# A change to a kernel

A Trainium2 kernel in Tile. Each change is traced through the code before it is run; then its result is given, and at the end why.

## The inputs

From the reference program:

~~~python
D_MODEL = 1024
BATCH = 1
SEQ = 1024
DEPTH = 2
CHUNK = 64
Q_BLOCK = 128
A_WIDTH = D_MODEL // 2
CONV_WIDTH = 31
B_WIDTH = D_MODEL // 2
LRU_BLOCKS = 8
LRU_BLOCK_DIM = B_WIDTH // LRU_BLOCKS
LRU_CONV_WIDTH = 4
LRU_C = 8.0
IN_WIDTH = 2 * A_WIDTH + 2 * B_WIDTH
DIFF_HEADS = D_MODEL // 128
DIFF_HEAD_DIM = 64
DIFF_V_DIM = 2 * DIFF_HEAD_DIM
QK_WIDTH = DIFF_HEADS * 2 * DIFF_HEAD_DIM
V_WIDTH = DIFF_HEADS * DIFF_V_DIM
ROPE_THETA = 10000.0
D_FF = ((8 * D_MODEL // 3 + 255) // 256) * 256
LN_EPS = 1e-5
DN_ALPHA = (2 * DEPTH) ** 0.25
DN_BETA = (8 * DEPTH) ** -0.25
N_EVEN = (DEPTH + 1) // 2
N_ODD = DEPTH // 2
NEG_INF = -1e30
DEPTH_2 = 1
N_MLSTM_HEADS = 4
MLSTM_WIDTH = D_MODEL // 2
V_HEAD_DIM = MLSTM_WIDTH // N_MLSTM_HEADS
QK_HEAD_DIM = V_HEAD_DIM // 2
QK_WIDTH_2 = N_MLSTM_HEADS * QK_HEAD_DIM
N_GATES = 4 * N_MLSTM_HEADS
CHUNK_2 = 128
N_FOURIER_GROUPS = 4
FOURIER_WIDTH = D_MODEL - MLSTM_WIDTH
FOURIER_GROUP_DIM = FOURIER_WIDTH // N_FOURIER_GROUPS
def setup_inputs(seed=0):
    out = dict(first_inputs(seed))
    for name, value in second_inputs(seed + 1).items():
        if name != "x":
            out[name + "_2"] = value
    return out
def setup_inputs(seed=0):
    import zlib
    import numpy as np
    out = dict(_drawn_inputs(seed))
    spreads = {}
    factors = {'even_cnorm_b': 3.012, 'even_b_a': 33.071, 'even_b_x': 8.0, 'odd_subln_g': 3.354}
    for name, (base, spread) in spreads.items():
        noise = np.random.default_rng([zlib.crc32(name.encode()), seed]).standard_normal(out[name].shape)
        drawn = base * np.exp(spread * noise) if base else spread * noise
        out[name] = __import__('jax').numpy.asarray(drawn.astype(out[name].dtype))
    for name, factor in factors.items():
        out[name] = (out[name] * factor).astype(out[name].dtype)
    return out
~~~

## The kernel

This version passes the check below. Parts that the changes do not touch are left out, as marked.

~~~python
import math
from contextlib import ExitStack
import numpy as np
import concourse.bass as bass
import concourse.tile as tile
from concourse import mybir
from concourse.masks import make_identity
F32 = mybir.dt.float32
F32R = mybir.dt.float32r
BF16 = mybir.dt.bfloat16
AF = mybir.ActivationFunctionType
ALU = mybir.AluOpType
AX = mybir.AxisListType
P = 128
S = 1024
D = 1024
KT = D // P
NTT = S // P
# ... lines 19 to 22 left out
LAMBDA_INIT = 0.8 - 0.6 * math.exp(-0.3)
NF1 = 2816 // P
NF2 = 4096 // P
NEG = -1.0e30
EARLY = (1, 1, 2, 2)
WD = {4: (0, 1, 1, 1, 1, 0, 0, 0), 6: (0, 1, 1, 1, 1, 1, 1, 0), 8: (1, 1, 1, 1, 1, 1, 1, 1)}
PARTS1 = ((8, "x"), (4, "u"), (4, "x"), (6, "u"))
PARTS2 = ((8, "x"), (6, "u"), (8, "x"), (6, "u"), (4, "x"))
L2 = 2
DV = 1
LEAD = 2
VU = ()
PK = 1
HM, HS, TQ, QO = 0, 2, 4, (0, 0, 0, 0, 0, 1, 1, 2)
LQ, QF = 5, (0, 0, 0, 0, 1, 1, 1, 1)
HT, HN, FT = (7,), (7,), 2
WS = 2
EV, AB = 1, 1
GC, GA = ((1,), (2, 3)), ((), (), (), ((0, 0),), ((1, 0), (0, 1)), ())
W0P, WOP, WQP, WVP = (), (), (), ()
ZU = 2
GR = ((8,), (9,), (10,), (4,), (5,), (6, 7, 11))
SG, SW, SH = 3, 9, 1
# ... lines 46 to 53 stand in the diff
NC1 = 0
EY = 2
W0 = 0
HA = 1
FF = (2, 2, 2, 2, 2, 2, 1, 1, 2, 1, 1, 2, 1, 1, 2, 1)
FW = (0, 0, 0, 0, 0, 0, 1, 1, 1, 1, 1, 1, 1, 1, 0, 0)
FE = (2, 2, 1, 1, 1, 0, 1, 0, 1, 0, 1, 0, 1, 0, 1, 1)
AF0, AS = 8, (0, 0, 0)
ME, MO = (0, 1, 2), (1, 0, 2)
NMV, N2 = 0, 1
LE, LO = 2, 2
LV, LF, TV, TF = 6, 4, 5, 3
COLS = {}
_n = 0
for _name, _w in (
    ("b_in", 16), ("conv_w", 124), ("conv_b", 4), ("cnorm_g", 4), ("cnorm_b", 4),
    ("lconv_w", 16), ("lconv_b", 4), ("b_a", 4), ("b_x", 4), ("lam", 4),
    ("subln_g", 1), ("b_ff1", 32), ("norm_w", 4), ("lqk", 4),
    ("b_ada", 32), ("mix_g0", 8), ("mix_b0", 8), ("ffn_g0", 8), ("ffn_b0", 8), ("mix_g1", 8),
    ("mix_b1", 8),
):
    COLS[_name] = _n
    _n += _w
NCOL = _n
ROWS = ["mix_g0", "mix_b0", "ffn_g0", "ffn_b0", "mix_g1", "mix_b1", "ffn_g1", "ffn_b1",
        "ln1_g", "ln1_b", "ln2_g", "ln2_b", "b_ff2", "b_gate", "c"] + [f"ada{m}" for m in range(6)]
# ... lines 80 to 83 left out
class Feat:
    def __init__(self, net):
        self.net, self.halves = net, [None, None]
    def __getitem__(self, h):
        if self.halves[h] is None:
            self.halves[h] = self.net.x16("xh"), self.net.x16("xl")
# ... lines 90 to 93 left out
class Blocks:
    def __init__(self, net):
        self.net, self.f, self.pairs, self.single = net, {}, {}, {}
    def pair(self, n):
        if n not in self.pairs:
            self.pairs[n] = self.net.x16("bh"), self.net.x16("bl")
        return self.pairs[n]
    def one(self, n):
        if n not in self.single:
            self.single[n] = [[self.net.u("bs", (P, 2, H512), F32R) for _ in range(2)] for _ in range(2)]
# ... lines 104 to 109 left out
    def put_one(self, n, j, src):
        hi, lo = self.one(n)
        for a in range(2):
            self.net.split(hi[a][:, :, blk(j)], lo[a][:, :, blk(j)], src[:, 2 * a:2 * a + 2, :])
    def put(self, i, f):
        self.f[i] = f
        if i < 4:
            hi, lo = self.pair("B")
            self.net.split(hi[:, :, blk(i)], lo[:, :, blk(i)], f)
        else:
            self.put_one("B22", i - 4, f[:, 4:8, :])
    def sums(self, i):
        j, v = i - 4, self.net.nc.vector
        r, l = self.f.pop(i), self.f.pop(j)
        ta, tb = (self.net.u("ts", (P, 2, 4, P)) for _ in range(2))
# ... lines 125 to 130 left out
        self.net.split(hi[:, :, blk(j)], lo[:, :, blk(j)], t8)
        self.put_one("T3", j, tb[:, 0])
        self.put_one("T4", j, tb[:, 1])
class Net:
    def __init__(self, ctx, tc, A):
# ... lines 136 to 139 left out
        self.cst = pool("cst", 1)
# ... lines 141 to 147 left out
        self.dram = pool("dr", 1, space=bass.MemoryType.DRAM)
        nc = self.nc
        self.ident = self.cst.tile([P, P], F32, name="ident")
        make_identity(nc, self.ident)
        self.col = self.cst.tile([P, NCOL], F32, name="col")
        nc.sync.dma_start(self.col, A["cols"])
        self.ones = self.cst.tile([P, P], F32, name="ones")
        nc.gpsimd.memset(self.ones, 1.0)
        self.mhalf = self.cst.tile([P, 8], F32, name="mhalf")
# ... lines 157 to 163 left out
    def u(self, name, shape=(P, D), dt=F32):
        return self.up.tile(list(shape), dt, tag="u", name=self.name(name))
    def x16(self, name, shape=(P, KT, H512), dt=F32R):
# ... lines 167 to 173 left out
    def pb(self, name):
        return self.psb.tile([P, D], F32, tag="b", name=self.name(name))
    def split(self, hi, lo, src, pool=False):
        self.nc.scalar.copy(hi, src)
        (self.nc.gpsimd if pool else self.nc.vector).tensor_sub(lo, src, hi.bitcast(F32))
    def raw(self, src, shape=(P, D)):
        r = self.rp.tile(list(shape), F32, tag="raw", name=self.name("raw"))
        self.nc.sync.dma_start(r, src)
        return r
    def wpair(self, r, shape=(P, D), up=False, pool=False):
# ... lines 184 to 190 left out
    def weight(self, src, shape=(P, KT, P), up=False, pool=False):
        return self.wpair(self.raw(src, shape), shape, up, pool)
# ... lines 193 to 197 left out
    def feat_steps(self, out, w, x, h):
        for k in range(KT):
            self.mm3(out, (w[0][:, k, :], w[1][:, k, :]),
                     (x[h][0][:, k, :], x[h][1][:, k, :]), k == 0, k == KT - 1)
            if k % 2:
                yield
# ... lines 204 to 206 left out
    def gb(self, g, b):
        t = []
        for n in (g, b):
            r = ROWS.index(n)
            t.append(self.u("gb"))
            self.nc.sync.dma_start(t[-1], self.A["rows"][r:r + 1, :].to_broadcast([P, D]))
# ... lines 213 to 217 left out
    def stats(self, t, n):
        nc = self.nc
        parts = (n + H512 - 1) // H512
        st = self.mp.tile([P, parts, 6], F32, tag=f"bn{parts}", name=self.name("st"), bufs=6)
        for j in range(parts):
# ... lines 223 to 231 left out
    def ln_stats(self, t):
        a = self.sums.pop(id(t), None)
        if a is None:
            mv, rs = self.stats(t, D)
# ... lines 236 to 238 left out
        nm, sq, rs = self.small("nm", 1), self.small("sq", 1), self.small("rs", 1)
        (nc.vector if NMV else nc.gpsimd).tensor_scalar(nm, a, -1.0 / D, None, op0=ALU.mult)
        junk = self.mp.tile([P, D], BF16, tag="t512", name=self.name("junk"), bufs=3)
        nc.scalar.activation(junk, t, AF.Square, bias=nm, accum_out=sq)
        self.rsqrt(rs, sq, 1.0 / D, EPS)
        self.moments[id(t)] = nm, rs, -1.0
    def ln_apply(self, t, gb=None, eng=None, out=None, acc=False, on_dve=False):
        nc = self.nc
        o = t if out is None else out
        mu, rs, sign = self.moments.pop(id(t))
        if gb is not None and eng is None:
# ... lines 250 to 252 left out
        elif on_dve:
            nc.vector.tensor_scalar(o, t, mu, rs, op0=ALU.subtract if sign > 0 else ALU.add, op1=ALU.mult)
        else:
            nm = self.small("nm", 1)
            nc.gpsimd.tensor_scalar(nm, mu, -sign, rs, op0=ALU.mult, op1=ALU.mult)
            nc.scalar.activation(o, t, AF.Identity, bias=nm, scale=rs)
            if gb is not None:
                eng[0].tensor_mul(o, o, gb[0])
                eng[1].tensor_add(o, o, gb[1])
    def pipe(self, stages, tiles=range(NTT)):
        n = len(tiles)
        for t in range(n + max(lag for lag, _ in stages)):
            for lag, f in stages:
                if 0 <= t - lag < n:
                    f(tiles[t - lag])
    def to_feat(self, t, i, x, g=None, b=None, nd=4, small=False):
        nc = self.nc
        if small:
            ps = [self.pa("tr") for _ in range(2)]
            pk = [ps[k // 4][:, blk(k % 4)] for k in range(KT)]
        else:
            p = self.pb("tr")
            pk = [p[:, blk(k)] for k in range(KT)]
        for k in range(KT):
            nc.tensor.transpose(pk[k], t[:, blk(k)], self.ident)
        if isinstance(x, Blocks):
            f = self.u("f", (P, KT, P))
            if g is None:
                for a in range(2):
                    src = ps[a] if small else p[:, half(a)]
                    nc.scalar.copy(f[:, 4 * a:4 * a + 4, :], src.rearrange("p (k t) -> p k t", k=4))
        elif g is not None:
            f = self.u("f", (P, KT, P))
        if g is not None:
            for k in range(KT):
# ... lines 288 to 293 left out
        elif not isinstance(x, Blocks):
# ... lines 295 to 300 left out
            f = p.rearrange("p (k t) -> p k t", k=KT)
# ... lines 302 to 306 left out
    def cols(self, name, n=KT):
        k = COLS[name]
        return self.col[:, k:k + n]
    def load_w_out(self, src, k0, pool=()):
        w = self.x16("woh", (P, 4, D)), self.x16("wol", (P, 4, D))
        for k in range(4):
            r = self.raw(src[:, k0 + k, :])
# ... lines 314 to 351 left out
    def mixer_even(self, xr, xn, start):
# ... lines 353 to 356 left out
        for h in range(2):
            r = self.rp.tile([P, KT, P], F32, tag="raw", name=self.name("raw"))
            w0.append([self.wp.tile([P, KT, P], F32R, tag="w", name=self.name("w0")) for _ in range(2)])
            for k in range(0, KT, 2):
# ... lines 361 to 381 left out
        ca = self.cst.tile([P, 8], F32, name="ca")
# ... lines 383 to 395 left out
        def a_proj(c):
# ... lines 397 to 402 left out
            if c > 0:
                proj(4 + c, gate)
                yield
                proj(c, val)
                return
            yield
# ... lines 409 to 452 left out
        def g_steps(cs):
            ws = [self.weight(A["w_in0"][8 + c], pool=8 + c in W0P) for c in cs]
            gs = [self.u("gel") for c in cs]
            for h in range(2):
                for c, w, g in zip(cs, ws, gs):
# ... lines 458 to 465 left out
                    yield
        def run(g):
            for _ in g:
                pass
        run(a_proj(0))
        conv(0, 0)
        for c in range(4):
# ... lines 473 to 478 left out
            run(g)
# ... lines 480 to 525 left out
        done = set()
        def once(f):
            def g(i):
                if (f, i) not in done:
                    done.add((f, i))
# ... lines 531 to 542 left out
        self.pipe(pre + [(2, prod_ab), (2, lambda i: prod_b(i + 4)), (3, norm)], range(4))
# ... lines 544 to 546 left out
        self.pipe(pre + [(0, lambda i: feat(i - 4)), (LE, prod_a), (LE + ME[0], more), (LE + ME[1], more),
                         (LE + ME[2], more), (LE + 1, norm), (LE + 2, feat), (LE + 3, more), (LE + 3, xn.sums)],
                  range(4, 8))
    def mixer_end(self, xr, xn, layer):
        def norm(i):
            self.ln_stats(xr[i])
            self.ln_apply(xr[i], on_dve=True)
            self.spill_x(layer, i, xr[i])
        def feat(i):
            self.to_feat(xr[i], i, xn, self.cols(f"mix_g{layer}"), self.cols(f"mix_b{layer}"), NDB[i], TSM)
# ... lines 557 to 564 left out
    def prepare(self, s0, s1, first=True, rest=True):
        nc, o = self.nc, {}
        shape = (P, KT, P)
# ... lines 568 to 596 left out
        return p
    def corner2(self, o, x, p, finish):
        self.term(p, o["A12"], x, "B21", False, True)
        finish(0, 0, p)
    def product(self, o, x, keep, finish, sum22, early):
        nc = self.nc
        if not early:
            px = self.corner(o, x, keep)
        py = self.pa("wy")
        self.term(py, o["S2"], x, "T2", True, True)
        nc.vector.tensor_add(py, py, keep)
        u2 = self.tmp("u2")
        nc.scalar.copy(u2, py)
        pz = self.pa("wz")
        self.term(pz, o["S1"], x, "T1", True, True)
        p5 = self.tmp("p5")
        nc.scalar.copy(p5, pz)
        nc.vector.tensor_add(pz, pz, u2)
        if not early:
            self.corner2(o, x, px, finish)
        self.term(py, o["S3"], x, "T3", False, True)
        sum22(py, p5)
        self.term(pz, o["S4"], x, "B22", False, True)
# ... lines 620 to 626 stand in the diff
        hd = [self.dram.tile([n, P, S], F32, name=self.name("hd")) for n, _ in parts]
        part_of = lambda f: max(j for j in range(len(parts)) if edges[j] <= f)
        ctx, kept = {}, {}
        def keep(q, m):
            n = q * nm + m
            if n // 2 not in kept:
                kept[n // 2] = self.u("keep", (P, 2, H512))
            return kept[n // 2][:, n % 2, :]
        def dst(q, i, h):
            c = ctx.setdefault(q, {})
            if i not in c:
                c[i] = self.u("g")
            return c[i][:, half(h)]
        def finisher(q, m):
            def finish(i, h, p):
                f, d = 2 * q + i, dst(q, i, h)
                done(m, f, d, p)
                if m == nm - 1:
                    j = part_of(f)
                    nc.sync.dma_start(hd[j][f - edges[j], :, half(h)], d)
            def sum22(py, p5):
                if m == 0:
                    c = dst(q, 1, 1)
# ... lines 650 to 654 left out
        order = [(q, m) for q in range(npair) for m in range(nm)]
        shares, begun, started = iter(EARLY), [], set()
# ... lines 657 to 659 left out
        def start():
            for _ in range(next(shares)):
                q, m = order[len(started)]
                started.add((q, m))
                o = self.prepare(src(2 * q, m), None, rest=False)
# ... lines 665 to 669 left out
        yield start
        def steps(n):
            if side is not None:
                for _ in range(n):
                    next(side, None)
        def prep(n):
            q, m = order[n]
            return self.prepare(src(2 * q, m), src(2 * q + 1, m), first=(q, m) not in started)
        def weights(j):
            n, kind = parts[j]
            out = ws[j] = []
            for f in range(edges[j], edges[j + 1]):
                r = down_weight(f)
                if kind == "u":
                    out.append(self.wpair(r, up=True))
                    yield
                    continue
                if (f - edges[j]) % 2 == 0:
                    t = self.x16("wd", (P, 4, D))
                e = 2 * ((f - edges[j]) % 2)
                self.split(t[:, e, :], t[:, e + 1, :], r)
                out.append((t[:, e, :], t[:, e + 1, :]))
                yield
        ws = {}
        o = prep(0)
        while begun:
            finish_first()
        for n, (q, m) in enumerate(order):
            nxt = prep(n + 1) if n + 1 < len(order) else None
            finish, sum22 = finisher(q, m)
            if nxt is None:
                for _ in weights(0):
                    pass
            self.product(o, x, keep(q, m), finish, sum22, (q, m) in started)
            if m == nm - 1:
                ctx.pop(q)
            if n % 2:
                kept.pop(n // 2)
            o = nxt
            steps(SD[n % 2])
        def tokens(j, i):
            n, hs = parts[j][0], []
            for a in range(0, n, 4):
                e = min(n, a + 4)
                shape = (P, 2, e - a, P)
                if add_half is None and j == len(parts) - 1:
                    t = self.rp.tile(list(shape), F32R, tag="raw", name=self.name("ht"))
                else:
                    t = self.wp.tile(list(shape), F32R, tag="w", name=self.name("ht"))
                raw = t[:, 1].bitcast(F32)
                nc.sync.dma_start(raw, hd[j][a:e, :, blk(i)].rearrange("f p t -> p f t"))
                self.split(t[:, 0], t[:, 1], raw)
                hs += [(t[:, 0, b, :], t[:, 1, b, :]) for b in range(e - a)]
            return hs
        todo = [(j, i) for j in range(len(parts)) for i in range(NTT)]
        hs = {}
        def ahead(n):
            if n < len(todo) and todo[n] not in hs:
                hs[todo[n]] = tokens(*todo[n])
        def before(j, i):
            n = NTT * j + i
            ahead(n)
            ahead(n + 1)
            if j == 0:
                load(i)
            return hs.pop((j, i)), ws[j]
        for j in range(len(parts) - 1):
            coming = weights(j + 1)
            for i in range(NTT):
                h, w = before(j, i)
                add(i, self.down_tile(i, h, w), j == 0, False)
                for _ in range(WD[parts[j + 1][0]][i]):
                    next(coming, None)
                steps(SDN[j])
            for _ in coming:
                pass
            ws.pop(j)
        last = len(parts) - 1
        if side is not None:
            for _ in side:
                pass
        def down(i):
            h, w = before(last, i)
            if add_half is not None and i in HT:
                for a in range(2):
                    p = self.pa("dn")
                    for j, l in enumerate(h):
                        self.mm3(p, l, [t[:, half(a)] for t in w[j]], j == 0, j == len(h) - 1)
# ... lines 758 to 764 stand in the diff
        wgu, wdn = A[f"w_gu{layer}"], A[f"w_dn{layer}"]
        st = {}
        def done(m, f, d, p):
            if m == 0:
                nc.scalar.activation(d, p, AF.Silu)
            else:
                nc.vector.tensor_mul(d, d, p)
        def load(i):
            if i == 0:
                st["gb"] = self.gb(f"mix_g{layer}", f"mix_b{layer}")
            xr.append(self.u("xr"))
            nc.sync.dma_start(xr[i], self.xs[layer][blk(i), :])
            nc.vector.tensor_mul(xr[i], xr[i], st["gb"][0])
            nc.vector.tensor_add(xr[i], xr[i], st["gb"][1])
        def add(i, p, first, last):
# ... lines 780 to 786 stand in the diff
        self.nc.sync.dma_start(self.xs[layer][blk(i), :], t)
    def tail(self, xr, g, b, after):
        st = {}
        x = Feat(self)
        self.qk0n = 0
        def norm(i):
            self.ln_stats(xr[i])
            self.ln_apply(xr[i], on_dve=True)
        def feat(i):
            if i == 0:
                st["gb"] = self.gb(g, b)
            self.to_feat(xr[i], i, x, self.cols(g), self.cols(b), small=TS0)
            self.nc.vector.tensor_mul(xr[i], xr[i], st["gb"][0])
            self.nc.vector.tensor_add(xr[i], xr[i], st["gb"][1])
        def fill(i):
            for _ in range(QO[i]):
                next(self.qk0)
                self.qk0n += 1
        return [(TV, lambda i: after(i, x)), (TQ, fill), (TF, feat), (1, norm)], x
    def odd_start(self):
        nc, A = self.nc, self.A
        self.spill = self.dram.tile([S, D], F32, name="spill")
        c0 = COLS["lqk"]
# ... lines 810 to 819 left out
        self.nlam = self.cst.tile([P, 1], F32, name="nlam")
# ... lines 821 to 825 left out
    def v_tile(self, x, w, v, i):
        p = self.pa("pv")
        for k in range(KT):
            self.mm3(p[:, :256], x.rows(k, i),
                     (w[k // 4][0][:, k % 4, :], w[k // 4][1][:, k % 4, :]), k == 0, k == KT - 1)
            if k % 4 == 3:
                yield
# ... lines 833 to 844 left out
    def mixer_odd(self, x, xr, xn, start):
        nc, A = self.nc, self.A
        od = self.dram.tile([S, D], F32, name="od")
        qkt, vt, ohs, rope = {}, {}, {}, []
        def qk(hd):
# ... lines 850 to 852 left out
            qkt[hd] = sq, hh, kl
            if hd == 0:
# ... lines 855 to 860 left out
            if hd in (7, HM):
                order.sort(key=lambda e: e[1])
            for which, h in order:
                if which not in ws:
                    ws[which] = self.weight(A["w_qk"][2 * hd + which], pool=which in WQP)
# ... lines 866 to 868 left out
                yield from self.feat_steps(p, w, x, h)
# ... lines 870 to 887 left out
                if hd == 7 and (which, h) == (1, 0):
                    out["w0"] = self.load_w_out(A["w_out1"], 0)
        def vals(pair, part):
            if part == 0:
                vals.w = self.v_weights(pair)
                vt[pair] = [self.u("v", (P, 4, 2 * P)) for _ in range(2)]
            for i in range(4 * part, 4 * part + 4):
                yield from self.v_tile(x, vals.w, vt[pair], i)
        stage = {}
        def scores(hd, i):
            sq, hh, kl = qkt[hd]
# ... lines 899 to 905 left out
            def mm(m):
                if ps[m] is None:
# ... lines 908 to 935 left out
            stage[hd, i] = pm[0], r
        def trans(hd, i):
            pm, r = stage[hd, i]
# ... lines 939 to 947 left out
            stage[hd, i] = ats, r
        def pv(hd, i):
            ats, r = stage.pop((hd, i))
            v = vt[hd // 2]
            vo = P * (hd % 2)
            if i == 0:
                ohs[hd] = self.u("oh", (P, NTT, P))
            oh = ohs[hd]
# ... lines 956 to 959 left out
            sq_ = self.small("junk", P)
            ss = self.small("ss", 1)
            nc.scalar.activation(sq_, po[:, 0:P], AF.Square, scale=r[:, 0:1], accum_out=ss)
            rs = self.small("rs", 1)
            self.rsqrt(rs, ss, 1.0 / P, EPS)
            nc.vector.tensor_scalar(rs, rs, r[:, 0:1], 1.0 - LAMBDA_INIT, op0=ALU.mult, op1=ALU.mult)
            nc.vector.tensor_scalar_mul(oh[:, i, :], po[:, 0:P], rs)
            if i == NTT - 1 and hd < 7:
                nc.sync.dma_start(od[:, hd * P:(hd + 1) * P].rearrange("(i p) d -> p i d", p=P), oh)
        out = {}
        otile = {}
        def heads4(i, h0):
            o = self.u("o", (P, H512))
            n = 4 if h0 == 0 else 3
            nc.sync.dma_start(o[:, 0:n * P], od[blk(i), h0 * P:(h0 + n) * P])
            pt = self.pa("pt")
            for k in range(4):
                nc.tensor.transpose(pt[:, blk(k)], o[:, blk(k)] if k < n else ohs[7][:, i, :], self.ident)
            yh, yl = otile[i] = self.y_tile()
            p3 = pt.rearrange("p (k t) -> p k t", k=4)
            nc.scalar.mul(yh, p3, self.c("subln_g"))
            nc.vector.scalar_tensor_tensor(yl, p3, self.c("subln_g"), yh.bitcast(F32),
# ... lines 982 to 988 stand in the diff
                nc.sync.dma_start(xr[i], spill[blk(i), :])
                for h in range(2):
                    p = self.pa("pw")
                    self.rows_half(p, y, w, h)
                    nc.vector.scalar_tensor_tensor(xr[i][:, half(h)], xr[i][:, half(h)], DN_ALPHA, p,
                                                   op0=ALU.mult, op1=ALU.add)
                    if h == 0 and i < NTT - 1:
                        heads4(i + 1, 0)
                    yield
            out["w"] = self.load_w_out(A["w_out1"], 4)
        def o_prod(i):
            p = self.rows_out(otile.pop(i), out["w"])
            nc.vector.scalar_tensor_tensor(xr[i], xr[i], 1.0, p, op0=ALU.mult, op1=ALU.add,
                                           accum_out=self.sum_of(xr[i]) if SO else None)
        self.qk0 = qk(0)
        yield
# ... lines 1005 to 1011 stand in the diff
                    next(self.qk0)
                    self.qk0n += 1
            else:
                for _ in self.qk0:
                    pass
            scores(*steps[n])
        for _ in self.qk0:
            pass
        last = first4()
        fill = iter(())
        for n, (hd, i) in enumerate(steps):
            if i == 0:
                if hd < 7:
# ... lines 1025 to 1035 stand in the diff
                left = list(shares[hd])
            k = left[i]
            for _ in range((k + 1) // 2):
                next(fill, None)
            trans(hd, i)
            if n + LEAD < len(steps):
                if steps[n + LEAD][1] == 0:
                    assert sum(left[:i]) >= 16
                scores(*steps[n + LEAD])
            for _ in range(k // 2):
                next(fill, None)
            pv(hd, i)
        for _ in last:
            pass
        norm, feat = self.mixer_end(xr, xn, 1)
        more = lambda i: start() if i == NTT - 1 else None
# ... lines 1052 to 1061 stand in the diff
        nc.scalar.activation(ca, ca, AF.Silu)
        def product(m, mc):
            add = 1.0 if m in (1, 2, 4, 5) else 0.0
            if m in (2, 5):
                return lambda: row(m, add, mc)
            j = 8 * (m - (m > 2))
            b0 = COLS["b_ada"] + j
            nc.vector.scalar_tensor_tensor(self.mod[:, j:j + 8], mc, add,
                                           self.col[:, b0:b0 + 8], op0=ALU.add, op1=ALU.add)
        def row(m, add, mc):
            r = self.rp.tile([P, D], F32, tag="raw", name=self.name("raw"))
            k = ROWS.index(f"ada{m}")
            nc.sync.dma_start(r[0:8, 0:P], A["rows"][k, :].rearrange("(j p) -> j p", p=P))
            p = self.pa("pm")
            nc.tensor.transpose(p[0:8, 0:P], mc, self.ident)
# ... lines 1077 to 1088 stand in the diff
                if k in (KA, KB) and todo is not None:
                    todo = todo()
            todo = lambda m=m, mc=mc: product(m, mc)
    def mod_row(self, m):
        r = self.u("mrow")
        self.nc.sync.dma_start(r, self.modd[m:m + 1, :].to_broadcast([P, D]))
        return r
    def b2_tail(self, xr):
        nc, A = self.nc, self.A
        self.spill2 = self.dram.tile([S, D], F32, name="spill2")
        st, x = {}, Feat(self)
        def norm1(i):
            if i == 0:
                st["gb"] = self.gb("ffn_g1", "ffn_b1")
            self.ln_apply(xr[i], st["gb"], acc=True)
            nc.sync.dma_start(self.spill2[blk(i), :], xr[i])
        def norm2(i):
            self.ln_apply(xr[i], on_dve=N2)
        def feat(i):
            if i == 0:
                st["w"] = self.v2_weights(0)
                self.kq = []
                self.v1 = []
# ... lines 1112 to 1116 left out
            self.to_feat(xr[i], i, x, self.mod[:, 8:16], self.mod[:, 0:8], ND2[i], TS)
        def vals(i):
            self.v2_tile(x, st["w"], i, 0)
# ... lines 1120 to 1125 left out
        return [(1, stats), (L2, stats), (LV, vals), (LQ, fill), (LF, feat), (1, norm1), (L2, norm2)], x
    def kq_steps(self, x, t, up=False):
        w = self.weight(self.A["w_in2"][t], up=up)
        self.kq.append(self.u("kq"))
        for h in range(2):
            p = self.pa("pi")
            yield from self.feat_steps(p, w, x, h)
            self.nc.scalar.mul(self.kq[t][:, half(h)], p, 0.125 if t >= 2 else 1.0)
    def v2_weights(self, q):
        src, n, m = (self.A["w_vg2"], 3, 2 * P + 16) if q == 0 else (self.A["w_v2"], 4, 2 * P)
        w = []
        for k in range(0, KT, n):
            e = min(KT, k + n)
            hi, lo = self.weight(src[:, k:e, :], (P, e - k, m), q in VU)
            w += [(hi[:, j, :], lo[:, j, :]) for j in range(e - k)]
        return w
    def v2_tile(self, x, w, i, q):
        p = self.pa("pv")
        n = 2 * P + 16 * (q == 0)
        for k in range(KT):
            self.mm3(p[:, :n], x.rows(k, i), w[k], k == 0, k == KT - 1)
# ... lines 1147 to 1150 left out
        while h < 2:
            n = 4 * i + 2 * q + h
            run = min(2 - h, 7 - n % 7)
# ... lines 1154 to 1157 left out
            self.nc.scalar.copy(self.v1[n // 7][:, n % 7:n % 7 + run, 0:P],
                                p[:, h * P:(h + run) * P].rearrange("p (h d) -> p h d", d=P))
            h += run
    def block2_mix(self, x, xr, xn, start):
        nc, A = self.nc, self.A
        spill, v1 = self.spill2, self.v1
        ogd = self.dram.tile([4, P, S], F32, name="ogd")
        zd = self.dram.tile([4, P, S], F32, name="zd")
# ... lines 1166 to 1190 left out
        for src, dst in ((gf, RF), (gi, RI)):
# ... lines 1192 to 1194 left out
            nc.gpsimd.tensor_copy(f3(zf)[:, :, 0:4], f3(src)[:, :, 0:4])
            nc.gpsimd.tensor_copy(f3(zb)[:, :, 4:8], f3(src)[:, :, 4:8])
# ... lines 1197 to 1222 left out
        for t, src, sign in ((pw, RF, 1.0), (pm, M, -1.0)):
            nc.scalar.mul(t[0:8, :], src[0:8, :], sign)
            nc.vector.scalar_tensor_tensor(t[32:40, :], src[0:8, :], sign, t[0:8, :].bitcast(F32),
# ... lines 1226 to 1238 left out
        def proj_steps(t, evac):
            w = self.weight(A["w_in2"][t])
            for h in range(2):
# ... lines 1242 to 1244 left out
                yield
# ... lines 1246 to 1271 left out
        for src, t in ((ST, TM[0]), (STr, TM[1])):
            p = self.pb("ptm")
            for j in range(8):
                nc.tensor.transpose(p[:, blk(j)], src[:, blk(j)], self.ident)
# ... lines 1276 to 1310 left out
        def states():
            for c in range(7):
                for g in range(4):
# ... lines 1314 to 1330 left out
                    yield
        zs = self.small("zs", 8)
        zk = {}
        def feats():
# ... lines 1335 to 1349 left out
            for group in GR:
                es = [(evz if t < 8 else evo)(t % 4) for t in group]
                w = [self.weight(A["w_in2"][t]) for t in group]
                for h in range(2):
                    for n in range(len(group)):
# ... lines 1355 to 1357 left out
                        yield group is GR[-1] and (n, h) == (len(group) - 1, 0)
        H = {}
        def weights(pr, e, dst):
            es = slice(64 * e, 64 * e + 64)
            for d in range(2):
# ... lines 1363 to 1372 left out
                yield
            for h in range(2):
# ... lines 1375 to 1380 left out
                yield
        def heads(pr, ws):
            by_head(pr)
            hp = H[pr] = [self.u("H", (P, 4, 2 * P)) for _ in range(2)]
            for j in range(8):
                for e in range(2):
# ... lines 1387 to 1406 left out
                    yield
# ... lines 1408 to 1421 left out
        def fourier():
            for q in range(4):
                for a, m in ((0, CC), (1, SS)):
# ... lines 1425 to 1431 left out
                    yield
            acc2 = [self.pb("pf") for _ in range(2)]
            acc = [acc2[g // 2][:, half(g % 2)] for g in range(4)]
            for q in range(4):
                dt = self.weight(A["dft_t"][q], (P, 2, H512))
                for g in range(4):
# ... lines 1438 to 1440 left out
                    yield
# ... lines 1442 to 1450 left out
            for g in range(4):
# ... lines 1452 to 1457 left out
                yield
        yfs, y2s = [], []
        sg, ws = states(), None
        for n, free in enumerate(feats()):
# ... lines 1462 to 1468 left out
            if free:
                for _ in wg:
                    pass
                sc = self.x16("sc", (P, 4, D), F32)
# ... lines 1473 to 1477 left out
                zq = self.x16("zq", (P, 4, D), F32)
# ... lines 1479 to 1482 left out
            elif ws:
# ... lines 1484 to 1488 left out
        uv = [self.x16("uv", (P, 4, D)) for _ in range(2)]
# ... lines 1490 to 1512 left out
        def prod_f(i):
            p, y = self.pb("yo"), ys[i][0]
            ys[i][2] = p
            for h in range(2):
                for k in range(4):
                    self.mm3(p[:, half(h)], (y[0][k], y[1][k]),
                             (w[0][0][:, k, half(h)], w[0][1][:, k, half(h)]), k == 0, False)
                    if k % 2:
                        yield
        wm = []
        def load_m():
            for k in range(4):
                wm.append(self.weight(A["w_out2"][:, k, :], (P, D), k in WP))
        def early():
            for _ in fg:
                yield
# ... lines 1529 to 1531 left out
            yield
            for i in range(EY):
                yield from prod_f(i)
# ... lines 1535 to 1547 left out
        def moments(i):
# ... lines 1549 to 1559 left out
            nm = self.small("nm4", 4)
            nc.vector.scalar_tensor_tensor(nm, m3[:, :, 0], -1.0, rs, op0=ALU.mult, op1=ALU.mult)
            ys[i].append((nm, rs, hh))
            xr.append(self.u("xr"))
            nc.sync.dma_start(xr[i], spill[blk(i), :])
        def prep(i):
            og, (nm, rs, hh) = ys[i][1], ys[i].pop()
            for h in range(4):
                nc.scalar.activation(hh[h], hh[h], AF.Identity, bias=nm[:, h:h + 1], scale=rs[:, h:h + 1])
# ... lines 1569 to 1576 left out
        def prod(i):
            if ys[i][2] is None:
                for _ in prod_f(i):
                    pass
            p, y = ys[i][2], ys.pop(i)[3]
            for h in range(2):
                for k in range(4):
                    self.mm3(p[:, half(h)], (y[0][:, k, :], y[1][:, k, :]),
                             (wm[k][0][:, half(h)], wm[k][1][:, half(h)]), False, k == 3)
            t = self.u("gm")
            nc.vector.tensor_mul(t, p, g1)
            nc.vector.scalar_tensor_tensor(xr[i], xr[i], ALPHA2, t, op0=ALU.mult, op1=ALU.add,
                                           accum_out=self.sum_of(xr[i]) if S2 else None)
        def norm1(i):
            self.ln_apply(xr[i], gb, acc=S3)
            self.spill_x(2, i, xr[i])
        def norm2(i):
            t = self.u("h2")
            self.ln_apply(xr[i], out=t, on_dve=True)
            h2[i] = t
        def feat(i):
            self.to_feat(h2.pop(i), i, xn, self.mod[:, 24:32], self.mod[:, 16:24], NDB[i], TF2)
        def more(i):
            if i == NTT - 1:
                start()
# ... lines 1602 to 1608 stand in the diff
        def done(m, f, d, p):
            nc.scalar.activation(d, p, AF.Relu, bias=self.c("b_ff1", f))
            nc.vector.tensor_mul(d, d, d)
        def down_weight(f):
            if f == 0:
                st["g2"] = self.mod_row(5)
            r = self.raw(A["w_f2"][f])
            nc.vector.tensor_mul(r, r, st["g2"])
            return r
        def load(i):
            if i == 0:
                st["b2"] = self.u("b2")
                r12 = ROWS.index("b_ff2")
                nc.sync.dma_start(st["b2"], A["rows"][r12:r12 + 1, :].to_broadcast([P, D]))
                nc.vector.tensor_mul(st["b2"], st["b2"], st["g2"])
            xr.append(self.u("xr"))
            nc.sync.dma_start(xr[i], self.xs[2][blk(i), :])
        def add(i, p, first, last):
            nc.vector.scalar_tensor_tensor(xr[i], xr[i], ALPHA2 if first else 1.0, p, op0=ALU.mult, op1=ALU.add,
                                           accum_out=self.sum_of(xr[i]) if last and S4 else None)
            if cnt[i] == 1:
                nc.vector.tensor_add(xr[i], xr[i], st["b2"])
            cnt[i] += 1
        def add_half(i, p, cs):
            nc.vector.tensor_add(xr[i][:, cs], xr[i][:, cs], p)
        def parts(i):
            return [half(0), half(1)] if i in HN else [slice(0, D)]
        def norm_a(i):
            if i == 0:
                st["gb"] = self.gb("ln2_g", "ln2_b")
            self.ln_stats(xr[i])
            t, g = xr[i], st["gb"][0]
            mu, _, sign = self.moments[id(t)]
            for c in parts(i):
                nc.vector.scalar_tensor_tensor(t[:, c], t[:, c], mu, g[:, c], op0=ALU.subtract if sign > 0 else ALU.add,
                                               op1=ALU.mult)
        def norm_b(i):
            t, b = xr[i], st["gb"][1]
            rs = self.moments.pop(id(t))[1]
            for c in parts(i):
# ... lines 1649 to 1655 stand in the diff
    out = {}
    x = g["x"][0]
    out["x"] = x
    out["xT"] = f(x.T.reshape(KT, P, 2, H512).transpose(2, 1, 0, 3))
    def tiles(w, n):
        k, m = w.shape
        return f(w.reshape(k // P, P, m // n, n).transpose(2, 1, 0, 3))
    def kmaj(w):
        return f(w.reshape(w.shape[0] // P, P, w.shape[1]).transpose(1, 0, 2))
    out["w_in0"] = tiles(g["even_w_in"][0], P)
    out["w_out0"] = kmaj(g["even_w_out"][0])
    wg = np.zeros((P, 8, P), np.float32)
    for j, n in enumerate(("even_w_a", "even_w_x")):
        for c in range(4):
            wg[0:64, 4 * j + c, 0:64] = g[n][0, 2 * c]
            wg[64:128, 4 * j + c, 64:128] = g[n][0, 2 * c + 1]
    out["w_gates"] = wg
    for l in range(2):
        a, b = tiles(g["ffn_w_gate"][l], P), tiles(g["ffn_w_up"][l], P)
        out[f"w_gu{l}"] = f(np.stack([a, b], axis=2))
        out[f"w_dn{l}"] = f(g["ffn_w_down"][l].reshape(NF1, P, D))
    wq = g["odd_w_qkv"][0]
    q, k = tiles(wq[:, :D], P), tiles(wq[:, D:2 * D], P)
    out["w_qk"] = f(np.stack([q, k], axis=1).reshape(16, P, KT, P))
    out["w_v"] = tiles(wq[:, 2 * D:], 2 * P)
# ... lines 1681 to 1702 left out
    put("b_ada", np.delete(g["b_ada_2"][0].reshape(6, D), (2, 5), 0).reshape(-1))
# ... lines 1704 to 1711 left out
    rows = np.zeros((len(ROWS), D), np.float32)
# ... lines 1713 to 1720 left out
    rows[15:21] = g["b_ada_2"][0].reshape(6, D)
    rows[13, :16] = g["b_gate_2"][0].reshape(4, 4)[[0, 2, 1, 3]].reshape(16)
    out["rows"] = rows
    out["w_ada"] = f(g["w_ada_2"][0].T.reshape(6, KT, P, D))
# ... lines 1725 to 1733 left out
    out["w_f2"] = f(g["w_ff2_2"][0].reshape(NF2, P, D))
# ... lines 1735 to 1740 left out
    sd = np.sin(th * ch * cd) * (cd > 0)
    ss = sc * np.concatenate([-sd, sd], axis=1)
    out["dft_c"] = f(np.stack([cc, ss], axis=1))
    t = np.arange(512, dtype=np.int64)[:, None]
    s_ = np.arange(1, 513, dtype=np.int64)[None, :]
    ang = 2.0 * math.pi * ((t * s_) % S) / S
    ct, st = np.cos(ang), np.sin(ang)
    st[:, 511] = 0.0
    st[0] = (-1.0) ** s_[0]
    out["dft_t"] = f(np.stack([ct, st], axis=1).reshape(4, P, 2, 512))
    a = np.arange(P)
    msk = np.zeros((P, 2, P), np.float32)
    msk[:, 0][a[:, None] > a[None, :]] = NEG
    msk[:, 1][a[:, None] < a[None, :]] = NEG
    out["mask"] = msk
    return out
def build(tc, A, out):
    with ExitStack() as ctx:
        net = Net(ctx, tc, A)
        xr, x = [], Blocks(net)
        stages, xo = net.tail(xr, "ffn_g0", "ffn_b0", net.odd_after(xr))
        run = net.ffn(x, xr, 0, stages)
# ... lines 1763 to 1769 stand in the diff
        for _ in odd:
# ... lines 1771 to 1777 stand in the diff
    import concourse.bacc as bacc
    from concourse.bass_utils import run_bass_kernel_spmd
    nc = bacc.Bacc("TRN2", target_bir_lowering=False, num_devices=1,
                   dynamic_dma_scratch_size=1024)
    arrays = layout(inputs)
    A = {}
    for n, a in arrays.items():
        A[n] = nc.dram_tensor(n, a.shape, mybir.dt.from_np(a.dtype), kind="ExternalInput").ap()
    out = nc.dram_tensor("y", (S, D), F32, kind="ExternalOutput").ap()
    with tile.TileContext(nc) as tc:
        build(tc, A, out)
    r = run_bass_kernel_spmd(nc, [arrays], core_ids=[0])
    return r.results[0]["y"].reshape(1, S, D)
~~~

## The check

Each version is built for the chip and then run in the instruction-level simulator with its race detector on. The run must end, and the outputs must be finite and agree with the reference within bounds. A version can fail by a data race, a semaphore race, a deadlock, NaN or inf, wrong values, a read of memory that it has not written, or a refusal by the build. The simulator fills memory that was never written with NaN and refuses most reads of bytes that still belong to an earlier tile. Tile gives a tile its slot at its first write; tiles of one tag take their slots in the order in which the code first writes them, while other ready work may be reordered; a deadlock over slots is found when the kernel is built.

## Change 1, to the kernel above

~~~diff
--- before.py
+++ after.py
@@ -46,8 +46,9 @@
 WE, WP = 0, (0, 1)
 LM, MF, AF2, TF2 = 5, (3,4,5), (0,1,2), True
 NDB = (4, 4, 4, 4, 2, 2, 2, 2)
-SD, SDN, KA, KB = (0, 1), (3, 1, 1, 0, 0), 1, 3
-FA, FB, FC = (3, 3, 3, 4, 4, 3, 2, 2), (4, 4, 4, 4, 1, 2, 2, 2), (2, 2, 2, 2, 1, 1, 1, 1)
+SD, SDN, KA, KB = (0, 1), (2, 1, 1, 0, 0), 1, 3
+FA, F5 = (3, 3, 3, 4, 4, 3, 2, 2), (2, 2, 3, 3, 3, 3, 2, 1)
+FB, FC = (4, 4, 4, 4, 4, 3, 2, 1), (2, 2, 2, 2, 1, 1, 1, 2)
 ND2 = (2,) * 8
 TS, TS0, TSM, T2 = True, False, True, 3
 SE, SO, S2, S3, S4 = 1, 0, 1, 0, 1
@@ -620,7 +621,7 @@
         finish(0, 1, pz)
         self.term(py, o["A22"], x, "T4", False, True)
         finish(1, 0, py)
-    def run_ffn(self, nf, x, src, nm, done, parts, down_weight, load, add, stages, side=None, add_half=None):
+    def run_ffn(self, nf, x, src, nm, done, parts, down_weight, load, add, stages, side=None, add_half=None, first_down=False):
         nc = self.nc
         npair = nf // 2
         edges = [sum(n for n, _ in parts[:j]) for j in range(len(parts) + 1)]
@@ -758,7 +759,7 @@
                     add_half(i, p, half(a))
                 return
             add(i, self.down_tile(i, h, w), False, True)
-        self.pipe([(0, down)] + stages if side is not None else stages + [(0, down)])
+        self.pipe([(0, down)] + stages if first_down else stages + [(0, down)])
         yield
     def ffn(self, x, xr, layer, stages, side=None):
         nc, A = self.nc, self.A
@@ -780,7 +781,7 @@
             nc.vector.scalar_tensor_tensor(xr[i], xr[i], DN_ALPHA if first else 1.0, p, op0=ALU.mult, op1=ALU.add,
                                            accum_out=self.sum_of(xr[i]) if last else None)
         return self.run_ffn(NF1, x, lambda f, m: wgu[f, :, m], 2, done, PARTS1, lambda f: self.raw(wdn[f]),
-                            load, add, stages, side)
+                            load, add, stages, side, first_down=layer == 1)
     def spill_x(self, layer, i, t):
         if i == 0:
             self.xs[layer] = self.dram.tile([S, D], F32, name=f"xs{layer}")
@@ -982,7 +983,6 @@
                                            op0=ALU.mult, op1=ALU.subtract)
         def first4():
             w = out["w0"]
-            heads4(0, 0)
             for i in range(NTT):
                 y = otile.pop(i)
                 xr.append(self.u("xr"))
@@ -1005,7 +1005,7 @@
         spill, nlam = self.spill, self.nlam
         vt[0] = self.v0
         steps = [(hd, i) for hd in range(8) for i in range(NTT)]
-        shares = [FA] * 6 + [FB, FC]
+        shares = [FA] * 5 + [F5, FB, FC]
         for n in range(LEAD):
             if HM == 0:
                 while self.qk0n < 9 + n * HS:
@@ -1025,11 +1025,14 @@
                     for _ in fill:
                         pass
                 def filler(hd=hd):
+                    if hd == 6:
+                        heads4(0, 0)
+                        yield from vals(3, 1)
                     if hd < 7:
                         yield from qk(hd + 1)
-                    if hd < 6:
+                    if hd < 5:
                         yield from vals(hd // 2 + 1, hd % 2)
-                    else:
+                    elif hd > 5:
                         for _ in last:
                             yield
                 fill = filler()
@@ -1052,10 +1055,8 @@
         sums = lambda i: xn.sums(i) if i >= 4 else None
         self.pipe([(0, lambda i: heads4(i, 4)), (LO + MO[0], more), (LO + 2, feat), (LO + 1, norm), (LO, o_prod),
                    (LO + MO[1], more), (LO + MO[2], more), (LO + 3, more), (LO + 3, sums)])
-    def ada(self):
+    def ada(self, ms):
         nc, A = self.nc, self.A
-        self.mod = self.cst.tile([P, 32], F32, name="mod")
-        self.modd = self.dram.tile([6, D], F32, name="modd")
         ca = self.u("cact")
         k = ROWS.index("c")
         nc.sync.dma_start(ca, A["rows"][k:k + 1, :].to_broadcast([P, D]))
@@ -1077,12 +1078,12 @@
             nc.vector.scalar_tensor_tensor(r[0:8, 0:P], p[0:8, 0:P], add, r[0:8, 0:P], op0=ALU.add, op1=ALU.add)
             nc.sync.dma_start(self.modd[m, :].rearrange("(j p) -> j p", p=P), r[0:8, 0:P])
         todo = None
-        for m in range(7):
-            if m < 6:
+        for m in (*ms, None):
+            if m is not None:
                 mc = self.small("mc", 8)
-            for k in range(KT if m < 6 else KB + 1):
+            for k in range(KB + 1 if m is None else KT):
                 yield
-                if m < 6:
+                if m is not None:
                     r = self.raw(A["w_ada"][m, k])
                     nc.vector.scalar_tensor_tensor(r, r, 1.0, ca, op0=ALU.mult, op1=ALU.mult,
                                                    accum_out=mc[:, k:k + 1])
@@ -1602,7 +1603,7 @@
         stats = lambda i: self.ln_stats(xr[i])
         self.pipe([(3, stats), (4, stats), (1, prep), (3, norm1), (4, norm2), (2, prod)] + [(m, more) for m in MF]
                   + [(LM, feat), (0, moments), (LM + 1, more), (LM + 1, lambda i: xn.sums(i) if i >= 4 else None)])
-    def block2_ff(self, x, xr, out):
+    def block2_ff(self, x, xr, out, side):
         nc, A = self.nc, self.A
         st = {}
         cnt = [0] * NTT
@@ -1649,7 +1650,7 @@
                 nc.vector.scalar_tensor_tensor(t[:, c], t[:, c], rs, b[:, c], op0=ALU.mult, op1=ALU.add)
                 nc.sync.dma_start(out[blk(i), c], t[:, c])
         return self.run_ffn(NF2, x, lambda f, m: A["w_f1"][f], 1, done, PARTS2, down_weight, load, add,
-                            [(FT, norm_b), (1, norm_a)], add_half=add_half)
+                            [(FT, norm_b), (1, norm_a)], side, add_half=add_half)
 def layout(inp):
     f = lambda a: np.ascontiguousarray(np.asarray(a, dtype=np.float32))
     g = {k: f(v) for k, v in inp.items()}
@@ -1763,7 +1764,9 @@
         net.mixer_even([], x, next(run))
         xr, x = [], Blocks(net)
         stages, x2 = net.b2_tail(xr)
-        run1 = net.ffn(x, xr, 1, stages, net.ada())
+        net.mod = net.cst.tile([P, 32], F32, name="mod")
+        net.modd = net.dram.tile([6, D], F32, name="modd")
+        run1 = net.ffn(x, xr, 1, stages, net.ada(range(5)))
         odd = net.mixer_odd(xo, [], x, next(run1))
         next(odd)
         next(run)
@@ -1771,7 +1774,7 @@
             pass
         next(run1)
         xr, x = [], Blocks(net)
-        run = net.block2_ff(x, xr, out)
+        run = net.block2_ff(x, xr, out, net.ada((5,)))
         net.block2_mix(x2, [], x, next(run))
         next(run)
 def kernel(**inputs):
~~~

### Trace

1. The hunks, in the diff's order.
   - Constants: `SDN[0]` 3 to 2; new `F5`; new `FB` and `FC`. These pace the generators.
   - `run_ffn` gains `first_down`, and the final `pipe` order now depends on it instead of on `side`. `ffn` passes `first_down=layer == 1`.
   - `first4` loses `heads4(0, 0)`; `filler` calls it at hd 6. Touches `otile[0]`, a "u" tile `o`, a `pa` PSUM tile and DRAM `od`.
   - `shares` becomes five `FA`, then `F5`, `FB`, `FC`.
   - `vals(3, 1)` moves from hd 5 to the front of hd 6: `vt[3][1]`, `vals.w`.
   - `ada` takes `ms`. `mod` (SBUF, `[P, 32]`) and `modd` (DRAM, `[6, D]`) are created in `build`.
   - `block2_ff` takes `side`. Layer 1 gets `ada(range(5))`, block 2 gets `ada((5,))`.

2. Pipe order. Before, only layer 1 had a side, so only layer 1 put `down` first. Now `first_down` is true for layer 1 only, and block 2 keeps the default False although it has a side. All three orders stay as they were.

3. Is every V part still produced? `vals(hd // 2 + 1, hd % 2)` for hd 0 to 4 gives (1,0), (1,1), (2,0), (2,1), (3,0). Head 6 gives (3,1). None is lost. `vals.w` of pair 3 is set at part 0 and is still the same attribute at hd 6. Between the two parts only `qk(6)` runs in code order, and before the change one `qk` also stood between two parts of a pair.

4. Is `vt[3][1]` written before `pv(6, i)` needs it? `v_tile` yields at k = 3 and k = 7, so on the printed lines four tiles make 8 yields. Head 6 takes `FB` = 4, 4, 4, 4, 4, 3, 2, 1. After i = 1 there have been 8 nexts, and the ninth, at i = 2, runs what follows the last yield. If `pv` reads key tiles only up to i, tile 4 is first read at i = 4, after at least 18 nexts. The body of `pv` is left out, but the causal reading fits `while self.qk0n < 9 + n * HS`, which issues `scores(0, 0)` after only the first halves of q and k.

5. Is `qkt[7]` ready for `scores(7, 0)`? It is issued at hd 6, i = 6. `sum(left[:6])` is 23, so the assert on 16 holds, and `(2 + 1) // 2` adds one: 24 nexts. `vals` takes 8 yields and `qk(7)` takes 4 × 4 = 16, so the code after the last `feat_steps` yield runs only on next 25. The question is whether block 0 needs that last evacuation. `if hd in (7, HM): order.sort(key=lambda e: e[1])` puts both h = 0 halves first, done by next 17, and the missing piece is an h = 1 half. Block 0 lies in h = 0. `scores(7, 1)` comes at i = 7 after 25 + 1 = 26 nexts, with `qk(7)` complete. Head 5 with `F5` has 16 by i = 6 plus 1 = 17, exactly 16 yields and the final evacuation. This closes.

6. Does `first4` find its inputs? Head 6's first next runs `heads4(0, 0)`, which reads `od` columns 0 to 511, stored by heads 0 to 3 at their i = 7; with n = 4 it never touches `ohs[7]`. `otile[0]` therefore exists before `otile.pop(0)`. `out["w0"]` is set inside `qk(7)`, which ends on next 25, and the same next enters `last`. Head 7 supplies 13 more nexts; the `for _ in last` after the loop finishes the rest and sets `out["w"]` before `o_prod`. The pool of `y_tile` is left out, so its longer life cannot be summed.

7. Layer 1's side. `ada(range(5))` has 5 × 8 + 4 = 44 yields. The order loop has 22 entries with `SD` = (0, 1), giving 11 nexts; the down loops give 2 × 8 + 8 + 8 = 32. That is 43, and `for _ in side: pass` before the last part drains the rest. Modulations 0 to 4 are complete before `block2_mix`: `mod` columns 0, 8, 16 and 24 for m = 0, 1, 3, 4, and `modd` row 2.

8. Who writes `modd` row 5, and when? Only `row(5, ...)`, by `nc.sync.dma_start(self.modd[m, :]..., r[0:8, 0:P])`. In `ada((5,))` the generator yields at the head of each k:
   - nexts 1 to 8 reach the yields of m = 5, and next 9 runs its k = 7 body and sets `todo`;
   - the `None` round has `KB + 1` = 4 yields, nexts 9 to 12;
   - the body at k = 1 runs on next 11, where `product` returns the lambda for `row`;
   - the body at k = 3 runs on next 13, and only there is `row` called.
   So row 5 is stored on the thirteenth next.

9. Who reads row 5? `down_weight(0)` does `st["g2"] = self.mod_row(5)`, a DMA from `self.modd[m:m + 1, :]` broadcast to a "u" tile. It is called by `weights(0)`, which is exhausted `if nxt is None`, before that trip's `product` and `steps`. For block 2, nf = 4096 // 128 = 32, npair = 16, nm = 1, so `order` has 16 entries and `nxt` is None at n = 15.

10. How many nexts has the side had by then? `steps(SD[n % 2])` gives one on each odd n: 1, 3, 5, 7, 9, 11, 13. That is 7. The step for n = 15 comes after `weights(0)`. Seven nexts end at the yield of k = 6 for m = 5; even `mc` lacks columns 6 and 7. The remaining nexts come in the part loops (`SDN[0]` = 2 per tile), after `g2` has been read and multiplied into part 0's weights.

11. Could another line advance the side earlier? The printed users are `steps` and the drain before the last part. Part of `start` and `finish_first` is left out. The changed count for layer 1, 43 of 44 yields, matches pacing by the printed users alone, as the old one did (11 + 24 + 16 = 51 of 52). Nothing printed supplies the six missing nexts.

12. Could Tile's dependencies save the read? A dependency from the row 5 store to the load requires the store to be traced first. Here the load is traced first, so the later store becomes a write after a read and must wait for it. Waiting cannot bring row 5 forward. In the old code `ada` covered m = 5 in layer 1's side, drained there, so row 5 existed long before block 2.

13. What does the read meet? `modd` is a DRAM tile of its own, but row 5's 4096 bytes are unwritten. The simulator holds NaN there. `nc.vector.tensor_mul(r, r, st["g2"])` would spread it over the w_f2 tiles, and `st["b2"]` takes it too.

14. Weighing. The attention reshuffle closes on its counts, with `y_tile`'s slots unseen. The read of `modd` row 5 before its only store follows from trace order and holds on every schedule. The underlying fault is a read of never-written memory; NaN would be its consequence if the simulator only carries the fill on. The forecast is a failure at `mod_row(5)` in block 2's `weights(0)`.

Verdict before the run: it reads memory that it has not written, or goes out of bounds (chance of passing: 4 in 100).

### Result

The version produced NaN or inf.

~~~text
NonfiniteError: modd_2731 has 131072 nan elements, 100%
~~~

## Trying a fix

Steps 8 to 13 found this fault: `modd_2731` is the modulation tensor, and 131072 is 128 × 1024, row 5 broadcast by `mod_row(5)`, all NaN. Thirteen nexts must precede `weights(0)`; only seven do. Doubling the odd steps where `nm` is 1 supplies fourteen and spares layer 1.

~~~diff
--- before.py
+++ after.py
@@ -708,5 +708,5 @@
                 kept.pop(n // 2)
             o = nxt
-            steps(SD[n % 2])
+            steps((3 - nm) * SD[n % 2])
         def tokens(j, i):
             n, hs = parts[j][0], []
~~~

Block 2 now takes two nexts at each odd n from 1 to 13, so the thirteenth, which stores row 5, is traced at n = 13, before `weights(0)` at n = 15; the load then waits for it. `cact` starts at the same trip and ends sooner. The new risk is slot order, since `raw` tiles come in pairs and `pm` takes PSUM between products. Nothing printed holds those slots there, so a pass is likely. Chance of passing: 88 in 100.

The patched version passed the check.

The pass confirms that row 5 is now stored before it is read; the slot order that the forecast feared gave no trouble in the check, and the patched version was not run on a chip. The patch cures the fault and keeps every part of the change; it gives up only the side's thinner spread over block 2's products. No other place needs mending.

## Why change 1 failed

Tile orders a load behind a store only if the store is traced first; traced the other way, the store waits behind the load. Before the change, layer 1's side also made row 5 and was drained there, ahead of block 2.

A chip would be harmed too, by the code's order alone: `g2` would hold whatever DRAM held and scale `w_f2` and `b_ff2` (not run).

The trace in hindsight. The forecast was right in its cause: steps 8 to 10 decided it, and their counts hold on recounting. The message settles how step 13's unwritten row shows itself: as NaN at the read of `modd`, which step 14 had ranked as a consequence.

Step 3 is false in "only `qk(6)` runs in code order": `heads4(0, 0)` stands before `yield from vals(3, 1)`, and scores, `trans` and `pv` run between the two parts as well. Its closing is unaffected.

Steps 4 and 6 lean on left-out bodies (`pv`, `y_tile`), and step 11 on part of `start` and `finish_first`. The failing run bears out step 11; the patched version, which keeps the reshuffle, settles 4 and 6 for the check.

To carry over. When a generator that stores a value is moved to a later phase, count the nexts it needs to reach the store and the nexts it gets before the first traced read; Tile orders a load after a store only if the store is traced first.
